# A change to a kernel

A Trainium2 kernel in raw Bass. Each change is traced through the code before it is run; then its result is given, and at the end why.

## The inputs

From the reference program:

~~~python
D_MODEL = 1024
BATCH = 1
SEQ = 512
DEPTH = 2
N_A_LAYERS = DEPTH // 2
N_B_LAYERS = DEPTH - N_A_LAYERS
D_SSM = D_MODEL
SSM_GROUP = 16
N_GROUPS = D_SSM // SSM_GROUP
STATE = 64
N_HEADS = 16
HEAD_DIM = 64
D_ATT = N_HEADS * HEAD_DIM
D_FF = 2816
CONV_W = 3
Q_BLOCK = 128
EPS = 1e-6
DT_MIN = 1e-3
DT_MAX = 1e-1
CTX_LEN = 256
GRID_W = 64
ROPE_BASE = 10000.0
GQA_HEADS = 8
GQA_KV_HEADS = 2
GQA_HEAD_DIM = 64
MLA_HEADS = 8
MLA_Q_RANK = 256
MLA_KV_RANK = 128
MLA_NOPE_DIM = 64
MLA_ROPE_DIM = 32
MLA_V_DIM = 64
ATTN_WIDTH = GQA_HEADS * GQA_HEAD_DIM + MLA_HEADS * MLA_V_DIM
ATTN_SPLITS = (GQA_HEADS * GQA_HEAD_DIM, GQA_KV_HEADS * GQA_HEAD_DIM, GQA_KV_HEADS * GQA_HEAD_DIM,
               MLA_Q_RANK, MLA_KV_RANK, MLA_ROPE_DIM, ATTN_WIDTH)
ATTN_IN = (GQA_HEADS + 2 * GQA_KV_HEADS) * GQA_HEAD_DIM + MLA_Q_RANK + MLA_KV_RANK + MLA_ROPE_DIM + ATTN_WIDTH
HY_WIDTH = D_MODEL
HY_ORDER = 2
HY_SHORT = 3
HY_BANDS = 16
HY_EMB = 1 + 2 * HY_BANDS
HY_FFN = 64
def setup_inputs(seed=0):
    out = dict(first_inputs(seed))
    for name, value in second_inputs(seed + 1).items():
        if name != "x":
            out[name + "_2"] = value
    return out
def setup_inputs(seed=0):
    import zlib
    import numpy as np
    out = dict(_drawn_inputs(seed))
    spreads = {}
    factors = {'norm_mix': 5.403,
     'norm_ffn': 2.794,
     'norm_kv': 5.363,
     'norm_final': 2.871,
     'ssm_a_re': 8.0,
     'ssm_b_re': 3.208,
     'ssm_b_im': 3.172,
     'ssm_c_re': 3.218,
     'ssm_c_im': 3.164,
     'ffn_conv_b': 8.0,
     'ctx_2': 3.129,
     'ada_b_2': 4.483,
     'norm_w_2': 4.952,
     'attn_q_norm_2': 8.0,
     'attn_k_norm_2': 8.0,
     'mla_q_norm_2': 8.0,
     'mla_kv_norm_2': 8.0,
     'hy_conv_b_2': 21.495,
     'hy_ffn_b1_2': 4.393,
     'hy_ffn_b2_2': 3.472,
     'hy_freq_2': 8.0}
    for name, (base, spread) in spreads.items():
        noise = np.random.default_rng([zlib.crc32(name.encode()), seed]).standard_normal(out[name].shape)
        drawn = base * np.exp(spread * noise) if base else spread * noise
        out[name] = __import__('jax').numpy.asarray(drawn.astype(out[name].dtype))
    for name, factor in factors.items():
        out[name] = (out[name] * factor).astype(out[name].dtype)
    return out
~~~

## The kernel

This version passes the check below. Parts that the changes do not touch are left out, as marked.

~~~python
from contextlib import ExitStack
import numpy as np
import concourse.bass as bass
from concourse import mybir
ALU = mybir.AluOpType
ACT = mybir.ActivationFunctionType
AX = mybir.AxisListType
F32 = mybir.dt.float32
F32R = mybir.dt.float32r
P = 128
D = 1024
KT = D // P
L = 512
LC = 256
LA = LC + L
F = 2816
FT = F // P
# ... lines 18 to 22 left out
HD = 64
# ... lines 24 to 26 left out
HALF = KT * P
HALVES = 2 * FT + 3 * KT
BIG = 29760
FB = L // 2
# ... lines 31 to 46 left out
def build(nc, A, out):
    ctx = ExitStack()
    with ctx:
        def sb(name, w):
            return ctx.enter_context(nc.sbuf_tensor(name, [P, w], F32))
        def sem(name):
            return ctx.enter_context(nc.semaphore(name))
# ... lines 54 to 56 left out
        sq = sb("sq", 4 * L)
        rms = sb("rms", L)
        scr = sb("scr", 4 * L)
        ada = sb("ada", 2 * 48)
        small = sb("small", 640)
        masks = ctx.enter_context(nc.sbuf_tensor("masks", [P, 2, P], mybir.dt.bfloat16))
        with nc.sbuf_tensor("Hb", [P, KT * L], F32) as Hb, nc.sbuf_tensor("ring", [P, SLOTS * PANEL], F32) as ring, \
# ... lines 64 to 74 left out
        ctx.enter_context(nc.sbuf_tensor("rest", [P, KT * L + SLOTS * PANEL + BIG], F32))
# ... lines 76 to 78 left out
        def mat(n):
            return mats[:, MATS[n] * P:(MATS[n] + 1) * P]
# ... lines 81 to 86 left out
        S = {n: sem(n) for n in (
            "consts_in", "x_in0", "x_in1", "x_in2", "x_in3", "ssm_in", "sq_ready", "sq_used", "h_ready", "x_ready",
            "dve_step", "act_step", "pool_step", "ssm_par_act", "ba_ready", "pw_ready", "hid_one", "d_in", "ada_in0",
            "ada_in1", "w_hi", "w_lo", "w_read", "h_raw", "yt_hi", "h_hi", "h_lo", "gate_hi", "ada_step",
            "ada_sums", "masks_ready", "ca_ready", "bbz_ready", "x_states", "k_diag", "t_zero", "t_in0", "t_in_pool0", "t_in1", "t_in_pool1", "t_in2", "t_in_pool2", "t_in3", "t_in_pool3",
            "conv_base", "silu_ready", "ln_ready", "sp_raw", "cum_done", "s_lat",
            "rn_ready", "ctx_ready", "lat_scaled", "x_normed", "sq_sum",
            "ks_hi", "ks_both", "qs_hi", "qs_both", "qs_last",
            "q_split", "k_split", "q_both0", "q_both1", "q_both2", "q_both3", "k_both",
            "w3_in", "conv_done", "lo_done", "k_rest", "q_low",
# ... lines 97 to 103 stand in the diff
            "arg_ready", "w3_mixed", "first_ready", "larger")}
        freed, filled, last_release, tile = [0] * 8, [0] * 8, [None] * 8, {}
        turn = [0]
        def take(pe, key, bank=None, n=1, release=None):
            if bank is None:
# ... lines 109 to 121 left out
        def ps(key, n=1):
            b = tile[key][0]
            return psum[:, b:b + n, :] if n > 1 else psum[:, b, :]
        def full(key):
            return bank_full[tile[key][0]], tile[key][1]
        def free(key):
            return tile[key][2]
        def fills(ins, key):
            ins.then_inc(bank_full[tile[key][0]], 1)
        def frees(ins, key):
            ins.then_inc(bank_free[tile[key][0]], 1)
# ... lines 133 to 174 left out
                              ("hy", 32), ("wo3", 8), ("end", 0)):
            HALVES_AT[name_] = n_
            n_ += count_
        def split_buf(name, k):
            return sq[:, (2 + k % 2) * L:(3 + k % 2) * L] if name == "nw1" else scr[:, (k % 4) * L:(k % 4 + 1) * L]
# ... lines 180 to 187 stand in the diff
        def values_read(n):
            p_ = n // 2
            return full(("o2", p_ // 2)) if p_ % 2 else (S["o2_part"], p_ // 2 + 1)
        block = ctx.enter_context(nc.Block())
        def bigv(at, w):
            return big[:, at:at + w]
# ... lines 194 to 198 left out
        BLOCKS, SIZE = 4, NC_ // 4
        AP = ring[:, 3 * PANEL:3 * PANEL + 2048].rearrange("p (a j r g) -> p a j r g", a=2, j=SIZE, r=2)
        LOCAL = bigv(P2 + 1536, 512).rearrange("p (a b r g) -> p a b r g", a=2, b=BLOCKS, r=2)
        ADDED = [sq[:, 1024 * i:1024 * i + 960].rearrange("p (j r g) -> p j r g", j=SIZE - 1, r=2) for i in range(2)]
        TURNED = rms[:, P:P + 192].rearrange("p (b r g) -> p b r g", b=BLOCKS - 1, r=2)
# ... lines 204 to 207 left out
        XST = bigv(XS, 65 * 64).rearrange("p (c r g) -> p c r g", c=65, r=2)
        CAR = bigv(CAO, 4608).rearrange("p (g j h) -> p g j h", g=GH, j=9)
        CAI = bigv(CAO + 4608, 4608).rearrange("p (g j h) -> p g j h", g=GH, j=9)
        BB = sq[:, 0:1024].rearrange("p (r g h) -> p r g h", r=2, g=GH)
# ... lines 212 to 228 left out
        H_PARTS = {"ffn0": (LATE_HI, LATE_LO), "kv": (LATE_HI, LATE_LO), "mix1": (HHI, HLO), "ffn1": (HHI, HLO),
# ... lines 230 to 262 left out
        KQ = [v[:, 3 * L:4 * L] for v in (scr, sq)]
# ... lines 264 to 267 left out
        LN_ = [scr[:, 0:ZW], sq[:, 0:ZW]]
# ... lines 269 to 273 left out
        SP_PARTS = ((512, ZW), (0, 512))
# ... lines 275 to 277 left out
        HA = bigv(0, KT * LA).rearrange("p (k t) -> p k t", k=KT)
        XC = Hb[:, 0:KT * LC].rearrange("p (k t) -> p k t", k=KT)
        LAT_HI = [f_hi[:, 6144 + k * L:6144 + (k + 1) * L] for k in range(KT)]
        LAT_LO = [v[:, at:at + L] for v, at in [(f_hi, 10240), (f_hi, 10752)] + [(f_lo, k * L) for k in range(5)] +
                  [(f_lo, 7680)]]
        QM = bigv(0, 4096).rearrange("p (h t) -> p h t", h=8)
# ... lines 284 to 297 stand in the diff
        ROPE = bigv(27648, 4 * L).rearrange("p (a t) -> p a t", a=4)
        KPE = Hb[:, 0:LA]
        QPE = [Hb[:, 1024 + g * L:1024 + (g + 1) * L] for g in range(2)]
        Z0 = bigv(0, 4096).rearrange("p (k t) -> p k t", k=KT)
        Z1 = bigv(4096, 4096).rearrange("p (k t) -> p k t", k=KT)
        Z2 = bigv(8192, 4096).rearrange("p (k t) -> p k t", k=KT)
        ZT = sq[:, :].rearrange("p (s n) -> p s n", s=4)
# ... lines 305 to 311 left out
        CS = scr[:, :].rearrange("p (a n) -> p a n", a=2)
        PD = bigv(26624, 2048)
        OCS = bigv(28672, 1024).rearrange("p (a n) -> p a n", a=2)
        SILU_G = (rms[:, 0:L], sq[:, 0:L])
# ... lines 316 to 328 left out
        HID = (sq[:, 0:512], bigv(28672, 512))
        EMB = bigv(29184, 512)
# ... lines 331 to 369 left out
        SUM_COLS = ffn_buf[:, 0:32 * (KT + 2)].rearrange("p (k n) -> p k n", k=KT + 2)
# ... lines 371 to 386 left out
        def _(pe):
# ... lines 388 to 395 left out
            def sum_product(o, w, v, first, last):
                for j in range(4):
                    i = pe.matmul(o[32 * j:32 * j + 32, 0:P], w, v[:, j * P:(j + 1) * P], start=first, stop=last,
                                  skip_group_check=True)
                return i
            def sums_before(name):
                o = take(pe, ("norm", name))
                pe.wait_ge(S["sq_sum"], sq_sums(name, KT - 2))
                ones = SUM_COLS[:, KT, :] if name == "nw0" else mat("ones")[:, 0:32]
# ... lines 405 to 412 left out
            def factor(name):
                def mid(t):
# ... lines 415 to 417 left out
                    if t == 1:
                        if name == "kv":
                            o = take(pe, ("rc", name))
                            pe.wait_ge(S["rn_ready"], WIDE_NORMS.index(name) + 1)
# ... lines 422 to 442 left out
            def spread(name):
# ... lines 444 to 446 left out
                pe.wait_ge(S["rn_ready"], WIDE_NORMS.index("nw0" if name == "final" else name) + 1)
# ... lines 448 to 454 left out
            def lin(name, w, nb, src, kts=KT, wait=None, n=L, ms=2, x_base=None, beside=None):
                for p_ in range(nb):
                    s, wp = panel(pe, w[p_][:, :], kts)
                    for m in range(ms):
                        key = (name, ms * p_ + m)
                        o = take(pe, key, release=x_release(x_base, ms * p_ + m))
                        for k in range(kts):
                            if wait and p_ == 0 and m == 0:
# ... lines 463 to 574 left out
            def lin_split(key_of, w, tiles, hi_wait, lo_wait, beside=None, x_base=None, h=(HHI, HLO), mid=None, row_last=False):
                h_of, l_of = [(lambda k, v=v: v[k] if isinstance(v, list) else v[:, k, :]) for v in h]
                for t in range(tiles):
                    key = key_of(t)
                    o = take(pe, key, release=x_release(x_base, t))
                    hi, lo = half_panel(pe, w[t][:, :], KT)
# ... lines 581 to 612 left out
            def ffn(l):
# ... lines 614 to 618 left out
                for m in range(KT):
                    key = (f"down{l}", m)
                    o = take(pe, key, release=x_release(8 + 16 * l, m))
                    for kc in range(3):
                        kn = min(KT, FT - KT * kc)
                        hi, lo = half_panel(pe, A[f"ffn_w_down{l}"][m][:, kc * HALF:kc * HALF + kn * P], kn)
# ... lines 625 to 646 left out
            for c in range(2):
                tiles = [take(pe, ("v", c, t)) for t in range(4)]
                for q in range(4):
                    hi, lo = half_panel(pe, A["kv_v"][4 * c + q][:, :], KT)
                    hi, lo = (w.rearrange("p k n -> p (k n)").rearrange("p (k n) -> p k n", k=2) for w in (hi, lo))
# ... lines 652 to 668 left out
            def scores(h):
# ... lines 670 to 680 left out
                for i in (1, 3, 2, 0):
# ... lines 682 to 685 left out
                    pe.matmul(zblk(o, i), KS[:, h, i * P:(i + 1) * P], Q_TWICE[h][:, i * P:L], start=i != 3, stop=False,
                              skip_group_check=True)
                    pe.matmul(zblk(o, i), K_ALONE[h % 2][i], Q_LOW[h // 2][:, i * P:L], start=False, stop=False,
                              skip_group_check=True)
                    m = pe.matmul(zblk(o, i)[:, 0:P], masks[:, 0, :], masks[:, 1, :], start=False, stop=False,
                                  skip_group_check=True)
# ... lines 692 to 694 left out
            def cumulate(h):
# ... lines 696 to 699 left out
                def tri(i, sp):
                    return pe.matmul(zblk(o, i), NEGTRI, sp[:, ZAT[i]:ZAT[i] + L - P * i], start=False, stop=True,
                                     skip_group_check=True)
# ... lines 703 to 720 left out
            def values(t, late):
# ... lines 722 to 731 left out
                for i in (1, 2, 3) if late else (0,):
                    for h in (2 * t, 2 * t + 1):
                        r = 64 * (h % 2)
                        m = pe.matmul(o[r:r + 64, i * P:L], VT[:, i, h * HD:(h + 1) * HD],
                                      WT[h % 4][:, ZAT[i]:ZAT[i] + L - P * i], start=i == 0, stop=i == 3,
                                      skip_group_check=True)
# ... lines 738 to 748 left out
            lin_split(lambda t: ("wo", t), A["attn_w_o"], 8, o_wait, o_wait, x_base=16, h=(LATE_HI, LATE_LO))
# ... lines 750 to 757 left out
            def keys(what, seg, src, n):
                wp, c0, c1 = {"ka": (kvp, 0, P), "ckv": (ckvp, 0, P), "kpe": (ckvp, P, 192)}[what]
                o = take(pe, (what, seg))
                for k in range(KT):
                    if what == "kpe":
                        r0 = 64 * (k % 2)
                        i = pe.matmul(o[r0:r0 + 64, 0:n], wp[:, k, c0:c1], src(k), start=k < 2, stop=k >= KT - 2,
                                      skip_group_check=True)
# ... lines 766 to 833 left out
            def sm_scores(n):
# ... lines 835 to 843 left out
                if n == 32:
                    pe.wait_ge(S["q_pe_in"], 128)
                    for t in range(4):
                        pe.wait_ge(*free(("qm", t)))
                        for seg in range(2):
                            pe.wait_ge(*free(("km", t, seg)))
                    pe.wait_ge(S["km_ready"], 8)
                qs = slice(qt * P, (qt + 1) * P)
                for c in range(2):
# ... lines 853 to 856 left out
                    else:
                        i = pe.matmul(o[:, c, 0:384], QM[0:96, h - 8, qs], KM[0:96, h - 8, ks], start=True, stop=True)
                fills(i, key)
            def sm_turn(n):
                for c in range(2):
# ... lines 862 to 870 stand in the diff
                t, q = p_ // 4, p_ % 2
                key = ("o2", p_ // 2)
                if q == 0:
                    take(pe, key, bank=6 + (p_ // 2) % 2)
                o = ps(key)
                if p_ == 0:
                    pe.wait_ge(*free(("va", 1)))
                    for m in range(6):
                        pe.wait_ge(*free(("vm", m)))
                for n in (2 * p_, 2 * p_ + 1):
                    for c in range(2):
                        pe.wait_ge(*free(("pt", n, c)))
                for m in range(6):
# ... lines 884 to 906 stand in the diff
                i_ = HID_BESIDE.index(m)
                o = take(pe, ("hid", i_))
                pe.wait_ge(*((S["hid_ready"], 1) if i_ else (S["hid_in"], 32)))
                w, h = (small[0:64, 64:128], HID[0][0:64, :]) if i_ else (small[0:33, 0:64], EMB[0:33, :])
                fills(pe.matmul(o[0:64, :], w, h, start=True, stop=True), ("hid", i_))
            enter_halves([full(("s", 39))])
            lin_split(lambda t: ("wo2", t), A["attn_w_out"], 8, lambda k: pe.wait_ge(S["g_hi"], k + 1),
# ... lines 914 to 916 left out
            pe.wait_ge(S["hid_one"], 1)
            pe.wait_ge(S["w3_mixed"], 8)
            pe.wait_ge(S["first_ready"], 3)
            def filter_norm(u):
# ... lines 921 to 923 left out
                for c in range(4):
                    i = pe.matmul(o[:, c:c + 1], FSUM[u % 2][:, c * P:(c + 1) * P], mat("ones")[:, 0:1], start=True, stop=True)
# ... lines 926 to 1010 left out
            lin_split(lambda t: (f"z{t // 8}" if t < 24 else "zg", t % 8), A["hy_in"], 32, h_hi_wait("nw1"), h_lo_wait("nw1"),
                      beside=convolve)
            lin_split(lambda t: ("wo3", t), A["hy_w_out"], 8, lambda k: pe.wait_ge(S["z_hi"], k + 1),
# ... lines 1014 to 1053 left out
        def _(act):
            steps = [0]
            def step(i):
                i.then_inc(S["act_step"], 1)
                steps[0] += 1
            def own():
                act.wait_ge(S["act_step"], steps[0])
            n_used, n_x = [0], [0]
            def norm(name, ready=None, then=None, mid=None):
# ... lines 1063 to 1065 left out
                if name in WIDE_NORMS[2:]:
                    act.wait_ge(*full(("rb", WIDE_NORMS[WIDE_NORMS.index(name) - 2])))
# ... lines 1068 to 1114 left out
            def root(name):
# ... lines 1116 to 1118 left out
                frees(act.activation(rows_of(name), ps(("norm", name))[:, 0:P], ACT.Sqrt,
                                     bias=col("eps") if name == "nw0" else eps, scale=1.0 / D), ("norm", name))
# ... lines 1121 to 1125 left out
            def context_root():
                act.wait_ge(*full(("norm", "ctx")))
                frees(act.activation(rows_of("ctx"), ps(("norm", "ctx"))[0:LC // 4, 0:P], ACT.Sqrt,
                                     bias=eps[0:LC // 4, :], scale=1.0 / D), ("norm", "ctx"))
# ... lines 1130 to 1150 left out
            for nb in range(4):
                for jt in range(2):
# ... lines 1153 to 1156 left out
                    for jj in range(2):
                        v = ps(key)[:, jj * 256:jj * 256 + 256].rearrange("p (g h) -> p g h", g=16)
                        i = act.activation(UTM[:, 16 * nb:16 * nb + 16, 2 * jt + jj, :], v, ACT.Copy,
                                           scale=R4[:, 2 * jt + jj:2 * jt + jj + 1])
# ... lines 1161 to 1206 left out
            def ffn(l):
# ... lines 1208 to 1216 left out
                def gate_hi(m):
                    act.wait_ge(*free((f"up{l}", 2 * m + 1)))
                    act.activation(FHI[:, m, :], SILU[:, m % 2, :], ACT.Copy).then_inc(S["gate_hi"], 1)
                for m in range(FT):
# ... lines 1221 to 1223 left out
                    act.activation(CONVG[:, m % 2, :], ZR[:, m % 2, :], ACT.Identity,
                                   bias=col(f"conv{l}", 3 * FT + m), scale=col(f"conv{l}", 2 * FT + m)) \
# ... lines 1226 to 1253 left out
            def key_parts(t):
                act.wait_ge(*free(("k", t)))
                for h in (2 * t, 2 * t + 1):
                    act.activation(KS[half(h), h, :], KQ[t % 2][half(h), :], ACT.Copy).then_inc(S["ks_hi"], 1)
# ... lines 1258 to 1271 left out
            for t in range(8):
                split_hi(HALVES_AT["q"] + t + 2)
                act.wait_ge(*free(("q", t)))
                for h in (2 * t, 2 * t + 1):
                    act.activation(Q_TWICE[h][half(h), :], KQ[t % 2][half(h), :], ACT.Copy).then_inc(S["qs_hi"], 1)
            def softplus(h):
# ... lines 1278 to 1287 left out
                for q, (lo, hi) in enumerate(SP_PARTS):
                    if h >= 1:
                        weights(h - 1, q)
                    act.activation(LN_[b][:, lo:hi], LN_[b][:, lo:hi], ACT.Ln, bias=1.0).then_inc(S["ln_ready"], 1)
            def weights(h, q):
# ... lines 1293 to 1295 left out
                lo, hi = SP_PARTS[q]
# ... lines 1297 to 1322 left out
            def lat_parts(ks):
                for k in ks:
                    act.wait_ge(S["h_ready"], 8 + k + 1)
                    act.activation(LAT_HI[k], HA[:, k, LC:LA], ACT.Copy).then_inc(S["lat_hi"], 1)
# ... lines 1327 to 1331 left out
            def small_squares(i):
# ... lines 1333 to 1337 left out
                for k, s in enumerate(src):
                    act.activation(sq[:, k * L:k * L + n], s, ACT.Square).then_inc(S["sq_ready"], 1)
# ... lines 1340 to 1361 left out
            act.activation(KPE[64:128, 0:LC], ps(("kpe", 0))[0:64, 0:LC], ACT.Copy).then_inc(S["kpe_half"], 1)
            evac(("ckv", 1), CKV[:, LC:LA])
# ... lines 1364 to 1366 left out
            act.activation(KPE[64:128, LC:LA], ps(("kpe", 1))[0:64, :], ACT.Copy).then_inc(S["kpe_half"], 1)
# ... lines 1368 to 1373 left out
            for i in range(8):
                if i < 6:
                    split_hi(n_lat + 8 + i)
                if i < 3:
                    small_root(6 + i)
# ... lines 1379 to 1391 stand in the diff
            for t in range(6):
# ... lines 1393 to 1402 stand in the diff
                    act.wait_ge(*values_read(n - 4))
                for c in range(1 + (n % 2 == 0)):
                    evac(("pt", n, c), PT[n % 4][:, 3 * c:3 * c + 3, :],
                         src=ps(("pt", n, c))[:, 0:384].rearrange("p (s n) -> p s n", s=3))
            def gated_hi(t):
                act.wait_ge(*free(("o2", 2 * t + 1)))
                if t == 0:
                    act.wait_ge(S["km_ready"], 8)
# ... lines 1411 to 1419 stand in the diff
                    gated_hi(GATED_AT.index(n))
                if n in (45, 47):
                    split_hi(HALVES_AT["wo2"] + (n - 45) // 2)
            gated_hi(7)
            def hidden(i):
                act.wait_ge(S["arg_ready"], 2 + i)
                act.activation(HID[i][0:64, :], ARG[0:64, :], ACT.Sin).then_inc(S["hid_ready"], 1)
# ... lines 1427 to 1438 left out
            def spectrum_odd(u, f):
                act.wait_ge(S["spec_used"], 2 * u + f)
                for a in (1, 3):
                    evac(("fs", u, f, a), scr[:, (a // 2) * 512:(a // 2) * 512 + 512])
# ... lines 1443 to 1477 left out
            def z_hi(k):
                act.wait_ge(S["gate2"], k + 1)
                act.activation(H_PARTS["wo3"][0][k], Z0[:, k, :], ACT.Copy).then_inc(S["z_hi"], 1)
            for n in range(32):
                w, t = n // 8, n % 8
                split_hi(n0 + n + 2)
                if w < 3:
                    act.wait_ge(*full((f"z{w}", t)))
                    act.activation((Z0, Z1, Z2)[w][:, t, :], ps((f"z{w}", t)), ACT.Identity,
                                   bias=col("hyb", 8 * w + t), scale=col("hyw", 24 + 8 * w + t)) \
# ... lines 1488 to 1512 left out
        def _(pool):
            steps = [0]
            def step(i):
                i.then_inc(S["pool_step"], 1)
                steps[0] += 1
            def own():
                pool.wait_ge(S["pool_step"], steps[0])
# ... lines 1520 to 1534 left out
            for hf in range(2):
                pool.dma_start(scr[16 * hf:16 * hf + 16, 0:GH], A["ssm_d"][:, hf * GH:(hf + 1) * GH]).then_inc(S["d_in"], 16)
# ... lines 1537 to 1543 left out
            step(pool.tensor_tensor(eye, mat("ident")[0:32, 0:16], mat("ident")[0:32, 16:32], ALU.add))
# ... lines 1545 to 1580 left out
            def other_half(sig, h, dst, src):
                pool.dma_start(dst[half(h + 1), :], src[half(h), :]).then_inc(S[sig], 16)
# ... lines 1583 to 1618 left out
            for n in range(HALVES):
# ... lines 1620 to 1622 left out
                if n == 2 * FT + 5:
                    pool.wait_ge(*full(("up1", 2 * FT - 1)))
                    pool.dma_start(XC[:, :, :], A["ctx"][:, :, :]).then_inc(S["ctx_in"], 16)
            pool.wait_ge(S["x_ready"], 32)
            pool.wait_ge(*full(("norm", "nw0")))
            pool.dma_start(ROPE[:, :, :], A["rope"][:, :, :]).then_inc(S["rope_in"], 16)
# ... lines 1629 to 1635 left out
            for t in range(4):
                for a in range(2):
                    own_, other = slice(64 * a, 64 * a + 64), slice(64 - 64 * a, 128 - 64 * a)
                    pool.wait_ge(S["q_split"], 4 * t + 2 * a + 2)
                    pool.dma_start(QS[other, 2 * t + a, :], Q_REST[own_, t, :]).then_inc(S[f"q_both{t}"], 16)
# ... lines 1641 to 1656 stand in the diff
            pool.dma_start(W3[0:65, :], A["hy_w3"][:, :]).then_inc(S["w3_in"], 16)
            pool.dma_start(DEC[:, :, :], A["decay"][:, :, :]).then_inc(S["dec_in"], 16)
            for t in range(6):
                split_lo(HALVES_AT["wo2"] + t + 2)
            for t in range(8):
                pool.wait_ge(*full(("wo2", t)))
            pool.dma_start(DFT[:, :], A["dft"][:, :]).then_inc(S["dft_in"], 16)
# ... lines 1664 to 1682 left out
        def _(dve):
            steps = [0]
            def step(i):
                i.then_inc(S["dve_step"], 1)
                steps[0] += 1
            def own():
                dve.wait_ge(S["dve_step"], steps[0])
            TT, TS, STT = dve.tensor_tensor, dve.tensor_scalar, dve.scalar_tensor_tensor
            def inv_rms(name):
                _, n, _, _ = norm_src(name)
                dve.wait_ge(*free(("norm", name)))
                if name in WIDE_NORMS:
                    dve.reciprocal(rows_of(name), rows_of(name)).then_inc(S["rn_ready"], 1)
# ... lines 1696 to 1702 left out
            def norm(name, gain, dst, shift=None, sig="h_ready"):
                src, n, _, _ = norm_src(name)
                r = inv_rms(name)
                for k, s in enumerate(src):
                    if shift is None:
                        STT(dst(k), s, gain(k), r, ALU.mult, ALU.mult).then_inc(S[sig], 1)
                    else:
                        step(STT(dst(k), s, gain(k), r, ALU.mult, ALU.mult))
                        if k:
                            dve.wait_ge(S["dve_step"], steps[0] - 1)
                            TS(dst(k - 1), dst(k - 1), shift(k - 1), None, ALU.add).then_inc(S[sig], 1)
                if shift is not None:
                    own()
                    TS(dst(k), dst(k), shift(k), None, ALU.add).then_inc(S[sig], 1)
# ... lines 1717 to 1759 left out
            for w in (1, 2, 4):
                lo = slice(1, 1 + w)
                hi = slice(1 + w, 1 + 2 * w)
# ... lines 1763 to 1802 left out
            dve.reciprocal(rows_of("mix0"), rows_of("mix0")).then_inc(S["rn_ready"], 1)
# ... lines 1804 to 1820 left out
            dve.tensor_copy(masks[:, 0, :], mat("ident")).then_inc(S["masks_ready"], 1)
# ... lines 1822 to 1832 left out
            for w in (1, 2, 4, 8):
                lo, hi = slice(0, w), slice(w, 2 * w)
# ... lines 1835 to 1873 left out
            for hf in range(2):
                gs = slice(16 * hf, 16 * hf + 16)
                for b in range(1, BLOCKS):
                    last, turned = XST[:, SIZE * b - 1, :, gs], TURNED[:, b - 1, :, gs]
# ... lines 1878 to 1915 left out
            def rest(name, k):
                hi, lo = H_PARTS[name]
# ... lines 1918 to 2034 left out
            def ffn(l):
# ... lines 2036 to 2042 left out
                def gate_lo(m):
                    dve.wait_ge(S["gate_hi"], FT * l + m + 1)
                    TT(flo(l, m), SILU[:, m % 2, :], FHI[:, m, :].bitcast(F32), ALU.subtract).then_inc(S["lo_done"], 1)
# ... lines 2046 to 2073 left out
                def finish(m):
# ... lines 2075 to 2078 left out
                    if m == 5:
                        dve.wait_ge(*free(("norm", "ctx")))
                        dve.reciprocal(rows_of("ctx"), rows_of("ctx")).then_inc(S["rn_ready"], 1)
                    for k in (1, 2, 3) if m == 4 else (m - 1,) if m > 4 else ():
                        add_square("nw0", k)
                    if m == 6:
                        dve.wait_ge(*full(("rb", "ctx")))
                        for k in range(KT):
# ... lines 2087 to 2089 left out
                            TS(XC[:, k, :], XC[:, k, :], adac(0, 0, k, 1), None, ALU.add).then_inc(S["ctx_ready"], 1)
# ... lines 2091 to 2138 left out
            dve.tensor_copy(NEGTRI, mat("negtri")).then_inc(S["neg_ready"], 1)
            dve.tensor_copy(NEGONES, mat("negones")).then_inc(S["neg_ready"], 1)
            for h in range(HEADS + 3):
                if h < HEADS:
                    for q, (lo, hi) in enumerate(SP_PARTS):
# ... lines 2144 to 2146 left out
                        STT(sp, z, 0.0, sp, ALU.max, ALU.add).then_inc(S["sp_raw"], 1)
# ... lines 2148 to 2150 left out
                        dve.tensor_copy(SPH[:, lo:hi], sp).then_inc(S["sp_hi"], 1)
                        dve.wait_ge(S["sp_hi"], n)
                        TT(SPL[:, lo:hi], sp, SPH[:, lo:hi].bitcast(F32), ALU.subtract).then_inc(S["sp_lo"], 1)
# ... lines 2154 to 2162 left out
            dve.reciprocal(rows_of("nw0"), rows_of("nw0")).then_inc(S["rn_ready"], 1)
# ... lines 2164 to 2171 left out
            for k in range(KT):
                dve.wait_ge(S["lat_hi"], k + 1)
                TT(LAT_LO[k], HA[:, k, LC:LA], LAT_HI[k].bitcast(F32), ALU.subtract).then_inc(S["lat_lo"], 1)
# ... lines 2175 to 2177 left out
            for name in SMALL_NORMS:
                o = [QA[:, int(name[2]), :]] if name[0:2] == "q_" else outs[name]
                gname = "qn" if name[0:2] == "q_" else gains[name]
                norm(name, lambda k: col(gname, k), lambda k: o[k], sig="qkv_ready")
                if name in ("cq", "cl"):
                    seg = ("cq", "cl").index(name)
                    half_, n = (KPE[64:128, 0:LC], KPE[64:128, LC:LA])[seg], (LC, L)[seg]
                    dve.wait_ge(S["kpe_half"], seg + 1)
                    dve.wait_ge(*full(("kpe", seg)))
                    frees(TT(half_, ps(("kpe", seg))[64:128, 0:n], half_, ALU.add), ("kpe", seg))
            dve.wait_ge(S["qkv_ready"], len(SMALL_NORMS) + 1)
            dve.wait_ge(S["rope_in"], 16)
            for t in (4, 0, 1, 2, 3):
                key = ("rot", t)
                q = QA[:, t, :] if t < 4 else KA2[:, LC:LA]
                rt = scr[:, (t % 2) * L:(t % 2 + 1) * L]
                dve.wait_ge(*full(key))
                frees(TT(rt, ps(key), ROPE[:, 1, :], ALU.mult), key)
                step(TT(q, q, ROPE[:, 0, :], ALU.mult))
                own()
                dve.wait_ge(*free(key))
                step(TT(q, q, rt, ALU.add))
                own()
                for a in range(2):
# ... lines 2202 to 2216 stand in the diff
            def rope_key():
                k_, turned = KPE[64:96, LC:LA], scr[64:96, 0:L]
                dve.wait_ge(*free(("kpe", 1)))
                step(TT(turned, KPE[96:128, LC:LA], ROPE[96:128, 3, :], ALU.mult))
                step(TT(k_, k_, ROPE[64:96, 2, :], ALU.mult))
                own()
# ... lines 2223 to 2242 stand in the diff
                    dve.wait_ge(*values_read(n - 4))
                dve.wait_ge(*full(key))
                frees(dve.tensor_copy(PT[n % 4][:, 3:6, :], ps(key)[:, 0:384].rearrange("p (s n) -> p s n", s=3)), key)
            def sm_gate(hp):
                t, key = hp // 2, ("o2", hp)
                g, o = G2[:, t, (hp % 2) * FB:(hp % 2 + 1) * FB], ps(key)
# ... lines 2249 to 2257 stand in the diff
                TT(HLO[:, t, :], G2[:, t, :], HHI[:, t, :].bitcast(F32), ALU.subtract).then_inc(S["g_lo"], 1)
# ... lines 2259 to 2275 stand in the diff
                a = ARG[0:64, :]
                kq = sq[0:64, 1024:1536]
                frees(TS(a, ps(("hid", i_))[0:64, :], col("fw", 1 + i_, 64), col("fw", 0, 64), ALU.add, ALU.mult),
                      ("hid", i_))
                dve.wait_ge(*free(("hid", i_)))
                step(TS(kq, a, 1.0 / TWO_PI, None, ALU.mult))
                own()
                step(TS(kq, kq, ROUND, None, ALU.add))
                own()
                step(TS(kq, kq, -ROUND, None, ALU.add))
                own()
                for cst in (PI_HI, PI_MID, PI_LO):
                    step(STT(a, kq, -cst, a, ALU.mult, ALU.add))
                    own()
                TS(a, a, PI_SAFE, -PI_SAFE, ALU.min, ALU.max).then_inc(S["arg_ready"], 1)
            def hidden(m):
                if m - 1 in HID_BESIDE:
                    hidden_arg(HID_BESIDE.index(m - 1))
                if m in (4, 6):
                    dve.wait_ge(S["w3_in"], 16)
                    for u in (m - 4, m - 3):
                        f, b, a = FORTH[u][0:65, :], BACKW[u][0:65, :], APART[u][0:65, :]
                        TT(a, f, b, ALU.subtract).then_inc(S["w3_mixed"], 1)
                        dve.wait_ge(S["w3_mixed"], 2 * u + 1)
                        TT(f, f, b, ALU.add).then_inc(S["w3_mixed"], 1)
                if m == 7:
                    dve.memset(EMB[0:65, 0:2 * P], 0.0).then_inc(S["first_ready"], 1)
                    dve.wait_ge(S["first_ready"], 1)
                    dve.wait_ge(S["hid_ready"], 2)
                    dve.wait_ge(S["hid_one"], 1)
                    for i, sign in enumerate((-1.0, 1.0)):
                        TS(FIRST[i][0:65, 0:1], HID[1][0:65, 0:1], sign, None, ALU.mult).then_inc(S["first_ready"], 1)
# ... lines 2308 to 2322 left out
            def decay(u):
# ... lines 2324 to 2330 left out
                for d, t in FILTERS:
# ... lines 2332 to 2334 left out
                    if (u, d, t) == (0, 1, 0):
                        dve.wait_ge(*free(("norm", "nw1")))
                        dve.reciprocal(rows_of("nw1"), rows_of("nw1")).then_inc(S["rn_ready"], 1)
# ... lines 2338 to 2470 left out
def _constants():
# ... lines 2472 to 2488 left out
    def ang(p, quarter):
        inv = (f(10000.0) ** (-np.arange(quarter, dtype=f) / f(quarter))).astype(f)
# ... lines 2491 to 2511 left out
    emb = np.concatenate([tl, np.cos(wl * bands), -np.sin(wl * bands)], axis=-1).astype(f)
# ... lines 2513 to 2569 left out
    two = lambda v: np.concatenate([v, v])[:, None]
# ... lines 2571 to 2596 left out
~~~

## The check

Each version is built for the chip and then run in the instruction-level simulator with its race detector on. The run must end, and the outputs must be finite and agree with the reference within bounds. A version can fail by a data race, a semaphore race, a deadlock, NaN or inf, wrong values, a read of memory that it has not written, or a refusal by the build. The simulator fills memory that was never written with NaN and refuses most reads of bytes that still belong to an earlier tile. The race detector takes semaphore waits and drains, with what follows from them, as order. Queue order serves between TensorE's matmuls and transposes, except in the row-tile case below; on another engine it does not order a compute instruction's write after an earlier compute instruction's read, whatever the distance. It also counts as data races, when nothing orders them, two engines on one PSUM bank and 32-partition quadrant, reads included; two matmuls from different row tiles of one tiling mode into one bank and quadrant; and two Pool instructions in which different Q7 cores both read or both write the same 16 partitions, the cores being counted from each operand's start partition. A wait on an engine's compute instruction covers its earlier compute instructions. Most reads of SBUF or PSUM bytes last written under another tensor's name are refused, padding included.

## Change 1, to the kernel above

~~~diff
--- before.py
+++ after.py
@@ -97,7 +97,7 @@
             "v_read",
             "neg_ready", "lat_hi", "lat_lo", "g_hi", "g_lo", "z_hi", "z_lo", "sp_hi", "sp_lo", "k_zeroed", "k_alone0", "k_alone1",
             "cols_in", "bc_in",
-            "diag", "o2_part",
+            "row_inv", "scaled", "o2_part",
             "rope_in", "roped", "q_pe_in", "km_ready", "neg_max", "hid_in", "hid_ready", "dec_in", "absr", "abs_used", "abs_sum",
             "evod", "spec_out", "spec_in", "spec_read", "spec_used", "yw", "cs_ready",
             "zs_ready", "z_ready", "gate2", "out_done", "ctx_in", "dft_in", "result_out", "kpe_ready", "kpe_half", "qkv_ready",
@@ -180,8 +180,7 @@
         NW1_ROWS = ((0, 1, 2), (3, 4, 5), (6, 7))
         SPLIT_AT = {n: KT * i for i, n in enumerate(("ffn0", "kv", "mix1", "ffn1", "nw1"))}
         FACTOR_LATER = ("ffn0", "kv", "ffn1")
-        def sm_scale(n):
-            return (HD ** -0.5) if n < 32 else 96 ** -0.5
+        HEAD_SCALE, MLA_SCALE = HD ** -0.5, 96 ** -0.5
         GATED_AT = (32, 34, 36, 38, 48, 56, 64)
         def sm_head(n):
             return 2 * (n // 8) + n % 2, (n // 2) % 4
@@ -284,14 +283,14 @@
         KH, KL = (f_hi[:, at:at + 2 * LA].rearrange("p (h t) -> p h t", h=2) for at in (4096, 4096 + 2 * LA))
         QS = h_lo[:, :].rearrange("p (h t) -> p h t", h=8)
         Q_REST = h_hi[:, 2048:4096].rearrange("p (k t) -> p k t", k=4)
-        PR = [sq[:, 0:LA], sq[:, LA:2 * LA], bigv(4096 + 4 * LA, LA)]
+        PR = [sq[:, 0:LA], sq[:, LA:2 * LA], bigv(4096 + 4 * LA, LA), scr[:, 1024:1024 + LA]]
+        ROW_INV = small[:, 616:624]
         QA = Hb[:, 2048:4096].rearrange("p (k t) -> p k t", k=4)
         KM = bigv(7936, 8 * LA).rearrange("p (h t) -> p h t", h=8)
         G2 = bigv(14080, 4096).rearrange("p (k t) -> p k t", k=KT)
         VA = bigv(18176, 6 * P).rearrange("p (s n) -> p s n", s=6)
         VM = bigv(18944, 6 * L).rearrange("p (s n) -> p s n", s=6)
         PT = [bigv(22016 + LA * i, LA).rearrange("p (s n) -> p s n", s=6) for i in range(4)]
-        DIAG = scr[:, 1024:2048].rearrange("p (b n) -> p b n", b=8)
         KA2 = bigv(25088, LA)
         CQ = bigv(25856, 2 * L).rearrange("p (k t) -> p k t", k=2)
         CKV = bigv(26880, LA)
@@ -862,9 +861,9 @@
                     key = ("pt", n, c)
                     o = take(pe, key, bank=4 + c)
                     if c == 0:
-                        pe.wait_ge(*free(("s", n)))
+                        pe.wait_ge(S["scaled"], n + 1)
                     for t in range(3):
-                        i = pe.transpose(o[:, t * P:(t + 1) * P], PR[n % 3][:, (3 * c + t) * P:(3 * c + t + 1) * P],
+                        i = pe.transpose(o[:, t * P:(t + 1) * P], PR[n % 4][:, (3 * c + t) * P:(3 * c + t + 1) * P],
                                          mat("ident"))
                     fills(i, key)
             def sm_values(p_):
@@ -884,23 +883,19 @@
                     for a in range(2):
                         h = 2 * t + a
                         v = VA[:, m, a * 64:a * 64 + 64] if h < 8 else VM[:, m, (h - 8) * 64:(h - 7) * 64]
-                        pe.matmul(o[64 * a:64 * a + 64, q * P:(q + 1) * P], v, PT[(2 * p_ + a) % 4][:, m, :],
+                        i = pe.matmul(o[64 * a:64 * a + 64, q * P:(q + 1) * P], v, PT[(2 * p_ + a) % 4][:, m, :],
                                   start=m == 0, stop=m == 5, skip_group_check=True)
-                for a in range(2):
-                    pe.wait_ge(S["diag"], 2 * p_ + a + 1)
-                    i = pe.matmul(o[64 * a:64 * a + 64, (2 + q) * P:(3 + q) * P], mat("ones")[:, 0:64],
-                                  DIAG[:, (2 * p_ + a) % 8, :], start=True, stop=True, skip_group_check=True)
                 if q:
                     fills(i, key)
                 else:
                     i.then_inc(S["o2_part"], 1)
-            for n in range(64 + 4):
+            for n in range(64 + 5):
                 if n < 64:
                     sm_scores(n)
-                if n >= 5 and n % 2 == 1:
-                    sm_values((n - 5) // 2)
-                if 2 <= n < 66:
-                    sm_turn(n - 2)
+                if n >= 6 and n % 2 == 0:
+                    sm_values((n - 6) // 2)
+                if 3 <= n < 67:
+                    sm_turn(n - 3)
             def hidden(m):
                 if m not in HID_BESIDE:
                     return
@@ -1379,13 +1374,13 @@
                     if i < 2:
                         small_squares(7 + i)
                 evac(("gate", i), G2[:, i, :], func=ACT.Silu)
-            def two_heads(key, first, second, n):
+            def two_heads(key, first, second, n, scale=1.0):
                 act.wait_ge(*full(key))
-                step(act.activation(first, ps(key)[0:64, 0:n], ACT.Copy))
-                own()
-                frees(act.activation(second, ps(key)[64:128, 0:n], ACT.Copy), key)
+                step(act.activation(first, ps(key)[0:64, 0:n], ACT.Copy, scale=scale))
+                own()
+                frees(act.activation(second, ps(key)[64:128, 0:n], ACT.Copy, scale=scale), key)
             for t in range(4):
-                two_heads(("qm", t), QM[0:64, 2 * t, :], QM[0:64, 2 * t + 1, :], L)
+                two_heads(("qm", t), QM[0:64, 2 * t, :], QM[0:64, 2 * t + 1, :], L, MLA_SCALE)
             for t in range(4):
                 for seg, (a, b) in enumerate(((0, LC), (LC, LA))):
                     two_heads(("km", t, seg), KM[0:64, 2 * t, a:b], KM[0:64, 2 * t + 1, a:b], b - a)
@@ -1393,10 +1388,10 @@
                 evac(("vm", t), VM[:, t, :])
             def sm_exp(n):
                 act.wait_ge(S["neg_max"], n + 1)
-                if n >= 3:
-                    act.wait_ge(*full(("pt", n - 3, 1)))
-                frees(act.activation(PR[n % 3].rearrange("p (a k) -> p a k", a=2), ps(("s", n), 2)[:, :, 0:384],
-                                     ACT.Exp, bias=small[:, 576 + n % 4:577 + n % 4], scale=sm_scale(n),
+                if n >= 4:
+                    act.wait_ge(*full(("pt", n - 4, 1)))
+                frees(act.activation(PR[n % 4].rearrange("p (a k) -> p a k", a=2), ps(("s", n), 2)[:, :, 0:384],
+                                     ACT.Exp, bias=small[:, 576 + n % 4:577 + n % 4],
                                      accum_out=small[:, 580 + n % 4:581 + n % 4]), ("s", n))
             def sm_evac(n):
                 if n >= 4:
@@ -1411,9 +1406,9 @@
                     act.wait_ge(S["q_split"], 16)
                     act.wait_ge(S["q_pe_in"], 128)
                 act.activation(HHI[:, t, :], G2[:, t, :], ACT.Copy).then_inc(S["g_hi"], 1)
-            for n in range(64 + 2):
-                if n >= 2:
-                    sm_evac(n - 2)
+            for n in range(64 + 3):
+                if n >= 3:
+                    sm_evac(n - 3)
                 if n < 64:
                     sm_exp(n)
                 if n in GATED_AT:
@@ -1641,16 +1636,29 @@
             pool.wait_ge(S["kpe_ready"], 1)
             pool.wait_ge(*free(("kpe", 0)))
             pool.wait_ge(*free(("kpe", 1)))
-            for h in range(8):
-                pool.tensor_copy(KM[64:96, h, :], KPE[64:96, :]).then_inc(S["km_ready"], 1)
-            for g in range(2):
-                pool.wait_ge(S["roped"], g + 1)
-                for j in range(4):
-                    pool.dma_start(QM[64:96, 4 * g + j, :], QPE[g][32 * j:32 * j + 32, :]).then_inc(S["q_pe_in"], 16)
-            pool.dma_start(small[0:64, 0:128], A["hy_w12"][:, :]).then_inc(S["hid_in"], 16)
-            pool.dma_start(EMB[0:33, :], A["emb"][:, :]).then_inc(S["hid_in"], 16)
-            pool.memset(HID[1][64:65, :], 1.0).then_inc(S["hid_one"], 1)
-            pool.wait_ge(S["hid_one"], 1)
+            def sm_weights(n):
+                pool.wait_ge(S["row_inv"], n + 1)
+                pool.tensor_scalar(PR[n % 4], PR[n % 4], ROW_INV[:, n % 8:n % 8 + 1], 1.0, ALU.mult, ALU.mult) \
+                    .then_inc(S["scaled"], 1)
+            for n in range(64):
+                sm_weights(n)
+                if n < 16 and n % 2 == 0:
+                    pool.wait_ge(S["scaled"], n + 1)
+                    pool.tensor_copy(KM[64:96, n // 2, :], KPE[64:96, :]).then_inc(S["km_ready"], 1)
+                    pool.wait_ge(S["km_ready"], n // 2 + 1)
+                elif n < 16:
+                    j = n // 2
+                    pool.wait_ge(S["roped"], j // 4 + 1)
+                    pool.dma_start(QM[64:96, j, :], QPE[j // 4][32 * (j % 4):32 * (j % 4) + 32, :]) \
+                        .then_inc(S["q_pe_in"], 16)
+                elif n == 16:
+                    pool.dma_start(small[0:64, 0:128], A["hy_w12"][:, :]).then_inc(S["hid_in"], 16)
+                elif n == 18:
+                    pool.dma_start(EMB[0:33, :], A["emb"][:, :]).then_inc(S["hid_in"], 16)
+                elif n == 20:
+                    pool.wait_ge(S["scaled"], n + 1)
+                    pool.memset(HID[1][64:65, :], 1.0).then_inc(S["hid_one"], 1)
+                    pool.wait_ge(S["hid_one"], 1)
             for i in range(2):
                 split_lo(HALVES_AT["wo2"] + i)
             pool.wait_ge(*full(("o2", 15)))
@@ -2202,15 +2210,21 @@
                     rr = slice(64 * a, 64 * a + 64)
                     v, hi, lo, sig = (QA[rr, t, :], QS[rr, 2 * t + a, :], Q_REST[rr, t, :], "q_split") if t < 4 else \
                         (KA2[rr, :], KH[rr, a, :], KL[rr, a, :], "k_split")
-                    dve.tensor_copy(hi, v).then_inc(S[sig], 1)
+                    if t < 4:
+                        TS(hi, v, HEAD_SCALE, None, ALU.mult).then_inc(S[sig], 1)
+                    else:
+                        dve.tensor_copy(hi, v).then_inc(S[sig], 1)
                     dve.wait_ge(S[sig], 2 * a + 1 + (4 * t if t < 4 else 0))
-                    TT(lo, v, hi.bitcast(F32), ALU.subtract).then_inc(S[sig], 1)
+                    if t < 4:
+                        STT(lo, v, HEAD_SCALE, hi.bitcast(F32), ALU.mult, ALU.subtract).then_inc(S[sig], 1)
+                    else:
+                        TT(lo, v, hi.bitcast(F32), ALU.subtract).then_inc(S[sig], 1)
             def rope_queries(g):
                 turned = scr[:, g * L:(g + 1) * L]
                 dve.wait_ge(*full(("qpe", g)))
                 dve.wait_ge(*full(("qturn", g)))
-                frees(TT(QPE[g], ps(("qpe", g)), ROPE[:, 2, :], ALU.mult), ("qpe", g))
-                frees(TT(turned, ps(("qturn", g)), ROPE[:, 3, :], ALU.mult), ("qturn", g))
+                frees(STT(QPE[g], ps(("qpe", g)), MLA_SCALE, ROPE[:, 2, :], ALU.mult, ALU.mult), ("qpe", g))
+                frees(STT(turned, ps(("qturn", g)), MLA_SCALE, ROPE[:, 3, :], ALU.mult, ALU.mult), ("qturn", g))
                 dve.wait_ge(*free(("qpe", g)))
                 dve.wait_ge(*free(("qturn", g)))
                 TT(QPE[g], QPE[g], turned, ALU.add).then_inc(S["roped"], 1)
@@ -2223,20 +2237,15 @@
                 TT(k_, k_, turned, ALU.add).then_inc(S["kpe_ready"], 1)
             def sm_max(n):
                 dve.wait_ge(*full(("s", n)))
-                mx = small[:, 588 + n % 4:589 + n % 4]
-                step(dve.tensor_reduce(mx, ps(("s", n), 2)[:, :, 0:384], AX.XY, ALU.max))
-                own()
                 if n >= 4:
                     dve.wait_ge(*free(("s", n - 4)))
-                TS(small[:, 576 + n % 4:577 + n % 4], mx, -sm_scale(n), None, ALU.mult).then_inc(S["neg_max"], 1)
+                dve.tensor_reduce(small[:, 576 + n % 4:577 + n % 4], ps(("s", n), 2)[:, :, 0:384], AX.XY, ALU.max,
+                                  negate=True).then_inc(S["neg_max"], 1)
             def sm_inv(n):
                 dve.wait_ge(*free(("s", n)))
-                inv = small[:, 616 + n % 8:617 + n % 8]
-                step(dve.reciprocal(inv, small[:, 580 + n % 4:581 + n % 4]))
-                own()
                 if n >= 8:
-                    dve.wait_ge(*values_read(n - 8))
-                TS(DIAG[:, n % 8, :], mat("ident"), inv, None, ALU.mult).then_inc(S["diag"], 1)
+                    dve.wait_ge(S["scaled"], n - 7)
+                dve.reciprocal(ROW_INV[:, n % 8:n % 8 + 1], small[:, 580 + n % 4:581 + n % 4]).then_inc(S["row_inv"], 1)
             def sm_evac(n):
                 key = ("pt", n, 1)
                 if n >= 4:
@@ -2249,9 +2258,7 @@
                 dve.wait_ge(*full(key))
                 if hp % 2 == 0:
                     dve.wait_ge(*free(("gate", t)))
-                step(TT(g, o[:, 0:FB], g, ALU.mult))
-                own()
-                frees(TT(g, o[:, FB:2 * FB], g, ALU.mult), key)
+                frees(TT(g, o[:, 0:FB], g, ALU.mult), key)
             def gated_lo(t):
                 dve.wait_ge(S["g_hi"], t + 1)
                 dve.wait_ge(*full(("s", 31)))
@@ -2259,17 +2266,17 @@
             for g in range(2):
                 rope_queries(g)
             rope_key()
-            for n in range(64 + 6):
+            for n in range(64 + 7):
                 if n < 64:
                     sm_max(n)
-                if 2 <= n < 66 and n % 2 == 1:
-                    sm_evac(n - 2)
                 if 1 <= n <= 64:
                     sm_inv(n - 1)
-                if n >= 9 and n % 4 == 1:
-                    sm_gate((n - 9) // 4)
-                if n - 2 in GATED_AT:
-                    gated_lo(GATED_AT.index(n - 2))
+                if 3 <= n < 67 and n % 2 == 0:
+                    sm_evac(n - 3)
+                if n >= 10 and n % 4 == 2:
+                    sm_gate((n - 10) // 4)
+                if n - 3 in GATED_AT:
+                    gated_lo(GATED_AT.index(n - 3))
             gated_lo(7)
             def hidden_arg(i_):
                 dve.wait_ge(*full(("hid", i_)))
~~~

### Trace

1. Hunks in order.
- H1: semaphore `diag` goes; `row_inv` and `scaled` arrive.
- H2: `sm_scale` becomes `HEAD_SCALE`, `MLA_SCALE`.
- H3: `PR` gains a fourth buffer `scr[:, 1024:1792]`; `ROW_INV = small[:, 616:624]`; `DIAG` (`scr[:, 1024:2048]`) goes.
- H4: PE `sm_turn` waits `scaled >= n+1` instead of `free(("s", n))` and reads `PR[n % 4]`.
- H5: `sm_values` loses the DIAG matmuls; the PE loop shifts by one trip.
- H6: `two_heads` scales QM rows 0:64.
- H7: `sm_exp` uses `PR[n % 4]`, waits `full(("pt", n-4, 1))`, no scale.
- H8: ACT loop shifts `sm_evac` to n-3.
- H9: Pool gains `sm_weights` and interleaves the KM copies, QM DMAs, hid DMAs and memset.
- H10: `q_split` writes carry `HEAD_SCALE`; `rope_queries` carries `MLA_SCALE`.
- H11: `sm_max` is one negated reduce; `sm_inv` is one reciprocal.
- H12: `sm_gate` has one multiply; the DVE loop shifts.

2. Scaling. For n < 32 the score is KH/KL against QS and Q_REST; both query parts now carry 0.125, a power of two, so hi plus lo equals 0.125·v. For n >= 32, QM rows 0:64 are scaled in `two_heads`, rows 64:96 come from QPE, whose two terms are both scaled; KM keeps scale 1.0. The exp bias is minus the maximum of already scaled scores. PR has queries on partitions, so the per-partition `ROW_INV` normalises each row before the transpose, which replaces the removed DIAG factor in `o[:, FB:2*FB]`. The arithmetic agrees.

3. Life of `PR[n % 4]`. ACT writes it in `sm_exp(n)` and frees ("s", n). DVE `sm_inv(n)` waits that free and increments `row_inv`. Pool waits `row_inv >= n+1`, scales in place, increments `scaled`. PE waits `scaled >= n+1`, transposes, fills ("pt", n, 1). `sm_exp(n+4)` waits `full(("pt", n, 1))`. For n = 0: row_inv 1, scaled 1, then exp(4). For n = 63: row_inv 64, scaled 64. Each link is a wait.

4. Small columns. Bias `576 + n%4`: the reduce waits `free(("s", n-4))`, the exp that last read it. Accumulator `580 + n%4`: exp(n) overwrites what `sm_inv(n-4)` read; exp(n) waits `neg_max >= n+1` from `sm_max(n)` at DVE trip n, after `sm_inv(n-4)` at trip n-3, and a wait covers earlier instructions of that engine. `ROW_INV[n%8]`: `scaled >= n-7` is `sm_weights(n-8)`. The hid DMA into `small[0:64, 0:128]` is disjoint from 576:624.

5. New buffer `PR[3] = scr[:, 1024:1792]`: first write is exp(3), after `neg_max >= 4`. DIAG's first write was by DVE in the same phase, so earlier DVE users are covered through `neg_max`. The rope scratch uses `scr[:, 0:1024]`. ACT calls `split_hi` at n = 45 and 47 for the first two halves; its body is left out. Halves 2 onward come on Pool after `full(("o2", 15))`, beyond every transpose.

6. Consecutive Pool instructions. The check counts two Pool instructions in which different Q7 cores both read or both write the same 16 partitions, counted from the start partition. The Trainium skill, "GPSIMD Engine Reference", states that consecutive Pool instructions are no barrier between cores. `sm_weights(n)` and `sm_weights(n+1)` both start at partition 0 with 128 partitions: same core for same partitions. The KM copy starts at 64, so cores 0 and 1 serve 64:96 where `sm_weights` uses cores 4 and 5. Before each copy stands `pool.wait_ge(S["scaled"], n + 1)`, after it `pool.wait_ge(S["km_ready"], n // 2 + 1)`; n = 0 gives 1 and 1, n = 14 gives 15 and 8. The memset at n = 20 is fenced the same way with `hid_one`. After the loop, `split_lo` follows `sm_weights(63)` with no printed wait; its body is left out; a full-width operand from partition 0 maps cores identically. `sm_weights(n+4)` rewrites the buffer of `sm_weights(n)` through the chain of step 3.

7. Cycle through the GQA phase? PE trip n: scores(n), values((n-6)/2), turn(n-3). ACT trip n: evac(n-3), exp(n). DVE trip n: max(n), inv(n-1), evac(n-3) for even n. turn(n-3) needs scaled(n-3), from inv(n-3) at DVE trip n-2, from exp(n-3) at ACT trip n-3. All are earlier trips. exp(n) needs turn(n-4), PE trip n-1. values(p) at trip 2p+6 needs evacuations of pt 2p (ACT trip 2p+3) and 2p+1 (ACT and DVE trip 2p+4). evac(m) waits values_read(m-4): m = 4 needs values(0) at PE trip 6, with turn(4) at trip 7. turn(m) takes banks 4 and 5 after evac(m-1), at trip m+2, which needs only turn(m-1) and exp(m+1). No backward edge.

8. Parity and ends. ACT evacuates c = 1 for even m; DVE trips 4..66 even give odd m = 1..63. PE range 69 gives values(31) at 68, turn(63) at 66. DVE range 71 gives `sm_gate` hp = 0 at 10 and hp = 15 at 70. ("o2", hp) fills at values(2hp+1), PE trip 4hp+8; the gate runs at DVE trip 4hp+10; the bank is retaken by values(2hp+4) at PE trip 4hp+14. Forward again.

9. `gated_hi`. At ACT trip n in GATED_AT, t needs free ("o2", 2t+1), DVE trip 8t+14. t = 3 at 38 needs DVE trip 38: max(38), inv(37), evac(35), gate(7). inv(37) needs exp(37); evac(35) needs turn(35), PE trip 38, scaled(35); gate(7) needs values(15), PE trip 36. None needs ACT beyond trip 38's exp. t = 4 at 48 needs 46, t = 5 at 56 needs 54, t = 6 at 64 needs 62. `gated_lo(t)` sits three trips later. `km_ready >= 8` arrives at Pool trip 14 and `q_pe_in >= 128` (8 × 16) after trip 15, both before n = 32.

10. Moved DMAs and copies: later than before, so prior readers stay covered. `q_pe_in` and `hid_in` are waited only at their totals, 128 and 32, so no partial count is ambiguous. `roped >= j//4+1` precedes each QPE read. QPE and KPE live in Hb columns 0:2048; HHI's location is left out, and its first write at t = 0 waits `km_ready` 8 and `q_pe_in` 128; HLO waits `full(("s", 31))` and `g_hi`.

11. PSUM bank sharing. ("s", n): DVE reduce, then ACT exp after `neg_max`. Banks 4 and 5 each have one reader after the fill. ("o2"): one DVE read after full. PE dropping `free(("s", n))` loses nothing, as `scaled` follows from it. values start=True for q = 1 clears bits only after q = 0's group has finished.

12. Legality. Pool `tensor_scalar` has SBUF operands only. Each STT has one PSUM input. `STT(lo, v, ..., hi)` starts both inputs at `rr`. For `negate=True`, an immediate `scale` on Copy, a Pool pointer scalar, and an STT writing a possibly float32r `lo`, the Trainium skill does not say; these remain builder risk, not shown faults.

13. No printed line yields a race, cycle or wrong value. The riskiest new access is the Pool in-place scaling of PR beside the KM copies, closed by `pool.wait_ge(S["scaled"], n + 1)` and `pool.wait_ge(S["km_ready"], n // 2 + 1)`; the `scr` overlap depends on unprinted lines. The forecast is a pass.

Verdict before the run: it passes the check (chance of passing: 66 in 100).

### Result

The version passed the check. It also gave the right result on a Trainium2 chip.

## Why change 1 passed

A near version failed with a data race:

~~~text
RaceCondition: Serialization hazard (Pool instruction with Q7 core 4 reading SBUF partitions 64-79 then Pool instruction with Q7 core 0 reading SBUF partitions 64-79): the earlier instruction is Pool instruction #406 and engine Pool is only synchronized with Pool instructions through #393 when the current instruction issues; two Q7 cores both reading, or both writing, the same 16 SBUF partitions at the same time can corrupt data and hang the Pool engine (seen on trn2 hardware). Make the Pool engine wait for the earlier instruction's completion before it issues the current one.
Earlier instruction:
[cut]
~~~

From that version to this one:

~~~diff
--- before.py
+++ after.py
@@ -1644,5 +1644,7 @@
                 sm_weights(n)
                 if n < 16 and n % 2 == 0:
+                    pool.wait_ge(S["scaled"], n + 1)
                     pool.tensor_copy(KM[64:96, n // 2, :], KPE[64:96, :]).then_inc(S["km_ready"], 1)
+                    pool.wait_ge(S["km_ready"], n // 2 + 1)
                 elif n < 16:
                     j = n // 2
@@ -1655,6 +1657,7 @@
                     pool.dma_start(EMB[0:33, :], A["emb"][:, :]).then_inc(S["hid_in"], 16)
                 elif n == 20:
+                    pool.wait_ge(S["scaled"], n + 1)
                     pool.memset(HID[1][64:65, :], 1.0).then_inc(S["hid_one"], 1)
-            pool.wait_ge(S["hid_one"], 1)
+                    pool.wait_ge(S["hid_one"], 1)
             for i in range(2):
                 split_lo(HALVES_AT["wo2"] + i)
~~~

The weak point is the Pool queue, where `sm_weights` now runs between operations that start at another partition. `pool.tensor_scalar(PR[n % 4], ...)` starts at partition 0, so Q7 core 4 reads partitions 64-79; `pool.tensor_copy(KM[64:96, n // 2, :], KPE[64:96, :])` starts at partition 64, so core 0 reads them, cores being counted from the operand's start partition. The deciding rule is the message's: two Q7 cores both reading, or both writing, the same 16 partitions need a wait on the earlier instruction's completion. The Trainium skill, "GPSIMD Engine Reference", states that consecutive Pool instructions are no barrier between cores.

The near version had no wait there. The message gives core 4 first (#406) and core 0 second, Pool being synchronized only through #393: likely `sm_weights(0)`, then the first KM copy. On trn2 this has been seen to corrupt data and hang the engine, as the message says; this near version was not run on a chip. `pool.wait_ge(S["scaled"], n + 1)` before the copy closes that pair. `pool.wait_ge(S["km_ready"], n // 2 + 1)` closes the reverse pair, copy then `sm_weights(n + 1)`; its removal alone is not run. Before the change the eight copies stood together, each starting at 64, so the same cores served the same partitions.

The trace in hindsight. Step 6 decided it, naming the cores and both waits: 1 and 1 at n = 0, 15 and 8 at n = 14. Step 9 holds in "None needs ACT beyond trip 38's exp", and with room to spare: `gated_hi(3)` at ACT trip 38 waits on the gate at DVE trip 38, whose latest ACT need is exp(37). Step 7 is too strong in "needs only turn(m-1) and exp(m+1)": from m = 5 on, evac(m-1) also waits `values_read` of m-5, which comes at PE trip m+1 at the latest, before turn(m) at trip m+3. Step 12 is false in "Each STT has one PSUM input": this holds for the two in `rope_queries`, while `STT(lo, v, HEAD_SCALE, hi.bitcast(F32), ...)` reads SBUF alone. Steps 5, 6 (`split_lo`) and 10 rested on left-out lines: the `split_hi` body, the `split_lo` body, HHI's place. The pass settles these and step 12's doubts on `negate=True`, the Copy scale, the Pool pointer scalar and the STT into `lo`; the chip run gave right values as well.

To carry over. When a change interleaves Pool compute instructions whose operands, both read or both written, start at different partitions but overlap in range, check that each is fenced from its neighbours on both sides by a wait that covers the earlier one's completion, or by an explicit drain.
